# A change to a kernel

A Trainium2 kernel in raw Bass. Each change is traced through the code before it is run; then its result is given, and at the end why.

## The inputs

From the reference program:

~~~python
D_MODEL = 1024
BATCH = 1
SEQ = 512
DEPTH = 2
N_A_LAYERS = DEPTH // 2
N_B_LAYERS = DEPTH - N_A_LAYERS
LRU_WIDTH = D_MODEL * 3 // 2
LRU_BLOCKS = 16
LRU_BLOCK_W = LRU_WIDTH // LRU_BLOCKS
CONV_WIDTH = 4
LRU_C = 8.0
N_Q_HEADS = 16
N_KV_HEADS = 2
GROUP = N_Q_HEADS // N_KV_HEADS
HEAD_DIM = 64
ATT_WIDTH = N_Q_HEADS * HEAD_DIM
WINDOW = 128
BLOCK = 128
EPS = 1e-6
DEPTH_2 = 1
GRID_W = 64
A_HEADS = D_MODEL // (2 * HEAD_DIM)
A_KV_HEADS = A_HEADS // 4
A_WINDOW = 128
A_BLOCK = 128
B_HEADS = D_MODEL // (2 * HEAD_DIM)
B_KH_MAX = 8
B_KW = 16
D_FF = 4 * D_MODEL
A_WIDTH = A_HEADS * HEAD_DIM
A_KV_WIDTH = A_KV_HEADS * HEAD_DIM
B_WIDTH = B_HEADS * HEAD_DIM
IN_WIDTH = A_WIDTH + 2 * A_KV_WIDTH + 3 * B_WIDTH + 2 * D_MODEL
_drawn_inputs = setup_inputs
def setup_inputs(seed=0):
    out = dict(first_inputs(seed))
    for name, value in second_inputs(seed + 1).items():
        if name != "x":
            out[name + "_2"] = value
    return out
def setup_inputs(seed=0):
    import zlib
    import numpy as np
    out = dict(_drawn_inputs(seed))
    spreads = {}
    factors = {'a_norm_g': 5.0,
     'a_gate_r_b': 8.0,
     'a_gate_i_b': 8.0,
     'kv_norm_g': 8.0,
     'k_norm_g': 8.0,
     'b_norm_g': 8.0,
     'q_norm_g': 8.0,
     'sinks': 27.527,
     'norm_mix_2': 8.0,
     'b_gate_2': 200.0,
     'sink_2': 8.0,
     'rpb_2': 43.338,
     'norm_mlp_2': 25.368,
     'norm_final_2': 22.863}
    for name, (base, spread) in spreads.items():
        noise = np.random.default_rng([zlib.crc32(name.encode()), seed]).standard_normal(out[name].shape)
        drawn = base * np.exp(spread * noise) if base else spread * noise
        out[name] = __import__('jax').numpy.asarray(drawn.astype(out[name].dtype))
    for name, factor in factors.items():
        out[name] = (out[name] * factor).astype(out[name].dtype)
    return out
~~~

## The kernel

This version passes the check below. Parts that the changes do not touch are left out, as marked.

~~~python
import concourse.bass as bass
from concourse import mybir
from contextlib import ExitStack
import numpy as np
F = mybir.dt.float32
R = mybir.dt.float32r
ACT = mybir.ActivationFunctionType
ALU = mybir.AluOpType
S = 512
D = 1024
KD = 8
# ... lines 12 to 17 stand in the diff
ROUNDS = 4
BIG = 1.0e30
LOG_AND_EXP = "natural_log_exp_and_others"
EXP_AND_TANH = "exp_and_others"
ORDER = (1, 0, 2)
CHUNKS = [3 * g + m for g in range(4) for m in ORDER]
PAR = {}
PAR_N = 0
for _n, _w in [("a_g", 8), ("kv_g", 8), ("b_g", 8), ("mix_g", 8), ("mlp_g", 8), ("fin_g", 8), ("cw", 48), ("cb", 12),
               ("br", 12), ("bi", 12), ("lam", 12), ("bg", 16), ("gq", 1), ("gk", 1), ("sinks", 16), ("sink2", 8)]:
# ... lines 28 to 37 left out
HBR, HBI, PL4, NL4, HBG, NSK, NSK2, GQ8, TMP = 0, 12, 24, 36, 48, 64, 80, 88, 96
# ... lines 39 to 42 left out
ADDS_TO = {"P1": "11", "P5": "22", "P6": "12", "P3": "12", "P7": "22", "P2": "11", "P4": "21"}
# ... lines 44 to 47 left out
    def wait_ge(self, sem, value):
        if self.had.get(id(sem), 0) < value:
            self.had[id(sem)] = value
            self.e.wait_ge(sem, value)
def merge(lanes):
    heads = []
    for n, lane in enumerate(lanes):
        tick = next(lane, None)
        if tick is not None:
            heads.append((tick, n, lane))
    while heads:
        first = min(heads, key=lambda h: (h[0], h[1]))
        heads.remove(first)
        tick = next(first[2], None)
        if tick is not None:
            heads.append((max(tick, first[0]), first[1], first[2]))
class Chunks:
# ... lines 65 to 71 stand in the diff
        b = self.at % self.ring
        self.at = b + 1
        self.bank[name], self.before[name], self.user[b] = b, self.user.get(b), name
    def take_in(self, name, b):
        self.bank[name], self.before[name], self.user[b] = b, self.user.get(b), name
    def run(self, name, k0, k1, k):
        for i in range(k0, k1):
            self.tiles.append((name, i, i == k - 1))
        if k1 == k:
# ... lines 81 to 90 stand in the diff
            for s in range(2):
                self.bank["dn", r, p, s] = REGION[p][s]
        for n, p in enumerate(PARTS):
            kk = PARTS[:n].count(p)
# ... lines 95 to 97 left out
            self.unit(("form", r, p, kk), 4)
        if r == ROUNDS - 1:
            t = len(self.tiles)
            self.down_unit(r, "P4", 0, [(s, k) for s in range(2) for k in range(KH)])
            for i in range(8):
                self.unit_of.append((len(self.units) + i // 2 % 2, 2 * (i // 4) + i % 2))
            self.units += [(("form", r, "P4", 0), t, t + 5), (("form", r, "P4", 1), t + 2, t + 7)]
    def down_unit(self, r, p, kk, steps):
        for s, k in steps:
# ... lines 107 to 109 left out
            self.tiles.append((name, k, k == KH - 1))
            if k == KH - 1:
                self.end[name] = len(self.tiles) - 1
                self.n_dve += 1
                self.added[name] = self.last_add.get((ADDS_TO[p], s), 0)
# ... lines 115 to 134 stand in the diff
        for name in names:
            self.run(name, 0, ks, k)
        for name in names:
            self.run(name, ks, k, k)
    def one(self, name, k):
        self.take(name)
# ... lines 141 to 145 left out
def gemm_plan():
    ch = Chunks()
    for g in range(4):
# ... lines 149 to 153 left out
        if g == 0:
            for c in range(3):
                ch.take(("conv", c))
            for k in range(KD):
                for c in range(3):
                    ch.run(("conv", c), k, k + 1, KD)
        else:
            for c in range(3 * g, 3 * g + 3):
                ch.one(("conv", c), KD)
        if g == 2:
            ch.take_in(("wa", 1), 6)
        if g > 1:
            ch.run(("wa", 1), 3 * g - 6, 3 * g - 3, 12)
# ... lines 167 to 172 stand in the diff
        ch.run(("wa", j), 0 if j > 1 else 6, 9, 12)
    for j in range(6):
# ... lines 175 to 180 stand in the diff
        ch.one(("bq", c), KD)
    ch.one(("kv", 1), KD)
    ch.ring = 2
    for c in range(4, 16):
        ch.one(("bq", c), KD)
    ch.ring = 3
    ch.group([("wb", j) for j in range(3)], KD, 4)
    ch.ring = 7
    for j in range(3, KD):
        ch.one(("wb", j), KD)
    ch.ring = 3
# ... lines 192 to 207 left out
    ch.ring = 7
# ... lines 209 to 228 left out
def build(nc, xT, wst, par, cst, nbias, wdn, fin, out):
    ctx = ExitStack()
    with ctx:
# ... lines 232 to 237 left out
        ch = gemm_plan()
        n_tiles = len(ch.tiles)
        n_units = len(ch.units)
        ring = [v for v, u in enumerate(ch.units) if u[0][0] == "ring"]
# ... lines 242 to 244 left out
        end = ch.end
# ... lines 246 to 263 left out
        bank = [ctx.enter_context(nc.psum_tensor(f"ps{i}", [128, 512], F))[:, :] for i in range(8)]
        SB, TB, PV, NB = (3, 4), (5, 6), 7, 7
# ... lines 266 to 272 left out
        gu_a, th_a, trr = (sb(n, [128, S], F, ph)[:, :] for n in ("gu", "th", "trr"))
        tii = [sb(f"tii{i}", [128, S], F, ph)[:, :] for i in range(2)]
# ... lines 275 to 339 left out
        warm_done, tile_done, nb_done = (sem(n) for n in ("warm_done", "tile_done", "nb_done"))
# ... lines 341 to 345 left out
        exp_lam, ci_done, xsh_done, th_done, gate_read, a_done, t_done, q2_done, c_done, yh_done = (
# ... lines 347 to 377 left out
        def drvc(a, b):
            return drv[:, a:b]
        ident = C_("ident")
        lo, hi = slice(0, 64), slice(64, 128)
# ... lines 382 to 395 left out
        ev_at, last = {}, 0.0
# ... lines 397 to 407 left out
        def wait_bank(q, name):
            p = ch.before[name]
            if p is None:
                return
            if p[0] == "vt":
                q.wait_ge(v_done, V_NO[p])
            elif p[0] in ("gr", "gi"):
                q.wait_ge(gate_read, ch.frees[p][1])
            else:
                q.wait_ge(ev_done, ev_no(p))
        def unit_free(q, v):
            if v >= NHL:
                q.wait_ge(tile_done, ch.units[v - NHL][2] + 1)
# ... lines 421 to 425 left out
        def form_there(q, r, p, kk):
# ... lines 427 to 430 left out
            else:
                b, done = {"P5": (t14, t1_done), "P6": (b11, t2_done), "P7": (b12, t3_done), "P4": (t14, t4_done)}[p]
                q.wait_ge(done, n)
# ... lines 434 to 454 left out
        for m, job in enumerate(jobs):
            first = {"s": 0, "w": 16, "n": 24}[job["kind"]]
# ... lines 457 to 477 left out
        for kind in SETS:
# ... lines 479 to 485 left out
        def p_tile(m, i):
            ring = Pt1 if jobs[m]["kind"] == "s" else Pt2
            x = 4 * (m - jobs[m]["first"]) + i if jobs[m]["kind"] == "s" else 4 * (m - 16) + i
            return ring[x % len(ring)], len(ring)
        def t_tile(m, kb):
            ring = PT1 if jobs[m]["kind"] == "s" else PT2
# ... lines 492 to 505 left out
        def keys(job):
            return slice(job["k0"] * 128, (job["k0"] + job["nk"]) * 128)
        NORM_AT = [22.0, A_END + 13.2, B_END + 9.8, C_END + 9.8, 4000.0]
        SPLIT = 5
        X_AT = [-8.0, -5.0, 1.0, 1.5, 8.0, 8.5, 9.0, 9.5]
        SQ_AT = [-2.0, -1.0, 6.0, 7.0, 10.0, 11.0, 12.0, 13.0]
        UNIT_AT = {1: 4.0, 2: 8.7, 3: 16.0, 4: 23.0}
# ... lines 513 to 534 stand in the diff
            return ev_at[HEAD_CHUNKS[i]]
        def sum_tick(i):
            return head_tick(i) + (5.2 if i == 0 else 3.6 if i == 4 else 4.6 if i < SPLIT else 5.0)
        def head_bank(i):
            return bank[2 if i > 4 else TB[1] if i % 2 else PV]
        SUMS = {1: "wa", 2: "wb", 3: "wc"}
        def gate_tick(c):
            return end["gi", c] + 1.2 + 3.5 * (c % 3 > 1)
        def root_tick(g):
            return ev_at["conv", 3 * g + 3] + 1.0 if g < 3 else gate_tick(3 * g + 2) + 5.0
        def scan_tick(c):
            g, m = c // 3, c % 3
            return ev_at["silu", c + 3] + 0.3 if g < 3 else root_tick(g) + 3.5 + 3.5 * m
        def y_tick(c):
            done = [step_at["prod", m, jobs[m]["nk"] - 1] for m in (7, 15)]
            return max(ev_at["bq", 8 + c] + 2.4, done[c // 4] + 1.4 + (1.1 if c > 3 else 6.0) * (c % 4))
# ... lines 551 to 565 left out
        def _(e):
# ... lines 567 to 579 left out
            def downs():
                for r in range(ROUNDS):
                    for n, (b, quarter, kk) in enumerate([(b11, 11, 0), (b12, 12, 0), (b11, 11, 1), (b12, 12, 1),
# ... lines 583 to 586 left out
                        else:
                            q.wait_ge(tile_done, C_END)
# ... lines 589 to 609 left out
            def biases():
                for h in range(8):
# ... lines 612 to 615 left out
                    q.wait_ge(tile_done, B_END)
                    e.dma_start(bst[h % 4][:, :, :], nbias[h]).then_inc(bias_in[h % 4], 16)
            def swaps():
                yield head_tick(0) + 9.3
                q.wait_ge(qn_done, 1)
                e.dma_start(ke[1][lo, :], qu[0][hi, :]).then_inc(swap_in, 16)
                e.dma_start(ke[0][hi, :], qu[0][lo, :]).then_inc(swap_in, 16)
                yield ev_at["z", 4] + 2.0
                q.wait_ge(ev_done, ev_no(("z", 4)))
                e.dma_start(kea[lo, 1, :], gu_c[0][hi, :]).then_inc(swap_in, 16)
                e.dma_start(kea[hi, 0, :], gu_c[0][lo, :]).then_inc(swap_in, 16)
# ... lines 627 to 637 left out
        def _(e):
            q = Stream(e)
            def x_ready(s, k):
                q.wait_ge(xh_done, 8 * s + k + 1)
                q.wait_ge(xl_done, 8 * s + k + 1)
                return xgh[:, k, :], xgl[:, k, :]
            def conv_there(c):
# ... lines 645 to 667 stand in the diff
                if kind in ("conv", "silu"):
                    return x_ready(0, k)
                if kind in ("gr", "gi"):
                    return conv_there(name[1])
# ... lines 672 to 700 left out
            def down_tile(name, k, high, low, stop):
# ... lines 702 to 708 left out
                e.matmul(o, a, high, start=(k == 0 and not on), stop=False, skip_group_check=on)
                e.matmul(o, a, low, start=False, stop=False, skip_group_check=on)
                e.matmul(o, b, high, start=False, stop=stop, skip_group_check=on).then_inc(tile_done, 1)
            def gemm():
# ... lines 713 to 719 stand in the diff
                        if name[0] == "wb" and ch.bank[name] == 2:
                            q.wait_ge(qn_done, 9)
                        if name[0] == "pb" and ch.bank[name] > 2:
                            q.wait_ge(ol_done, 8)
                    q.wait_ge(hi_done, 1 if t < 3 else u + 2)
                    q.wait_ge(lo_done, 1 if t < 3 else u + 2)
                    if name[0] == "dn":
                        if k == 0 and name[1] == 0:
                            q.wait_ge(xtok_done, 4)
                            q.wait_ge(xd_done, 4)
                        half = slice(512 * (k % 2), 512 * (k % 2) + 512)
                        down_tile(name, k, wh_t[:, u % NHL, half], wl_t[:, u % NHL, half], stop)
# ... lines 732 to 739 stand in the diff
                        q.wait_ge(xh_done, 1)
                        e.matmul(o, high, xgh[:, 0, :], start=True, stop=False)
                        e.matmul(o, low, xgh[:, 0, :], start=False, stop=False)
                        q.wait_ge(xl_done, 1)
                        e.matmul(o, high, xgl[:, 0, :], start=False, stop=False).then_inc(tile_done, 1)
                        continue
                    a, b = moving(name, k)
                    e.matmul(o, high, a, start=(k == 0), stop=False)
                    e.matmul(o, high, b, start=False, stop=False)
                    e.matmul(o, low, a, start=False, stop=stop).then_inc(tile_done, 1)
# ... lines 750 to 768 left out
            def turn_x():
                for s in range(2):
# ... lines 771 to 774 left out
                    for n in (s, 2 + s):
                        for j in range(KD):
                            done = e.transpose(bank[2 * (n // 2) + j // 4][:, blk(j % 4)], xt[:, j, blk(n)], ident)
                        done.then_inc(xturn_done, 1)
            def warm_up():
                yield -60
                q.wait_ge(zero_in, 1)
                for n in (S, S, S // 2):
                    done = e.matmul(bank[6][:, 0:n], ssq[:, 0:128], ssq[:, 0:n], start=True, stop=True)
                done.then_inc(warm_done, 1)
# ... lines 785 to 800 left out
            def turn_v(name, src, tick, o):
# ... lines 802 to 807 left out
                for n in range(NBLK):
                    done = e.transpose(o[:, blk(n)], src[:, blk(n)], ident)
                done.then_inc(vturn_done, 1)
            def scores(kind):
                for m in range(*SETS[kind][:2]):
                    job = jobs[m]
                    for i in (0, 2):
# ... lines 815 to 818 left out
                        for p, r in ((0, lo), (1, hi)):
                            if kind == "s":
# ... lines 821 to 824 left out
                                own, seen = q1[r, 4 * g + a, blk(job["n"])], ke[g][r, keys(job)]
                            elif kind == "w":
# ... lines 827 to 829 left out
                                own, seen = qa[r, a, blk(job["n"])], kea[r, job["g"], keys(job)]
                            else:
# ... lines 832 to 835 left out
                                own = qb[r, c, blk(a)]
# ... lines 837 to 840 left out
                            e.matmul(score_place(m, i + p), own, seen, start=True, stop=True).then_inc(score_done, 1)
            def turns(kind):
                for m in range(*SETS[kind][:2]):
                    job = jobs[m]
                    for kb in range(job["nk"]):
# ... lines 846 to 852 left out
                        for i in range(4):
                            q.wait_ge(nrm_done, 4 * m + i + 1)
                            done = e.transpose(bank[TB[t % 2]][:, blk(i)], p_tile(m, i)[0][:, blk(kb)], ident)
                        done.then_inc(turn_done, 1)
            def prods(kind):
                for m in range(*SETS[kind][:2]):
                    job = jobs[m]
                    half = job["half"]
                    for kb in range(job["nk"]):
# ... lines 862 to 872 left out
                        first, final = kb == 0 and half == 0, kb == job["nk"] - 1 and half == 1
                        if kind == "n":
                            for i in range(2):
                                a = 2 * half + i
                                for p, r in ((0, lo), (1, hi)):
                                    h = 2 * job["c"] + p
                                    done = e.matmul(grid_block(bank[PV][r, :], a), Vb[:, key_block(a, kb), 64 * h:64 * h + 64],
                                                    src[:, blk(2 * i + p)], start=first and i == 0, stop=final and i == 1)
                        else:
                            v = V1 if kind == "s" else Va
                            g = job["g"]
                            for p, r in ((0, lo), (1, hi)):
                                done = e.matmul(bank[PV][r, 256 * half:256 * half + 256], v[:, job["k0"] + kb, 64 * g:64 * g + 64],
                                                src.rearrange("p (c h t) -> p c h t", c=2, h=2)[:, :, p, :], start=first, stop=final)
                        done.then_inc(prod_done, 1)
# ... lines 888 to 896 left out
        def _(e):
# ... lines 898 to 919 left out
            def first_high():
                for k in range(KD):
# ... lines 922 to 924 left out
                    e.activation(xgh[:, k, :], xt[:, k, :], ACT.Copy, scale=P_("a_g", k)).then_inc(xh_done, 1)
# ... lines 926 to 935 left out
            def norm(s):
# ... lines 937 to 939 left out
                if s:
                    q.wait_ge(ev_done, ev_no([("silu", 11), ("bq", 15), ("z", 33)][s - 1]))
                e.activation(rstd, bank[NB], ACT.Ln, bias=C_("eps", 0)).then_inc(ln_done, 1)
                q.wait_ge(ln_done, s + 1)
                e.activation(rstd, rstd, ACT.Exp, scale=-0.5).then_inc(rstd_done, 1)
            def copy_x():
                for s in range(2):
                    for n, h in ((s, 1), (2 + s, 0)):
                        yield UP_AT[0] + (17.5, 27.5)[s] + n // 2
                        q.wait_ge(xturn_done, 2 * s + n // 2 + 1)
                        q.wait_ge(tile_done, C_END)
                        e.activation(xtok[:, n, 512 * h:512 * h + 512], bank[2 * (n // 2) + h], ACT.Copy).then_inc(xtok_done, 1)
            def row_norms():
                for i, n in enumerate((2, 3, 0, 1)):
# ... lines 954 to 959 left out
                    e.activation(stat[:, 1, n:n + 1], stat[:, 0, n:n + 1], ACT.Identity, scale=1.0 / D, bias=C_("eps", 0)).then_inc(half_var, 1)
                for i, n in enumerate((2, 3, 0, 1)):
# ... lines 962 to 968 left out
                    e.activation(stat[:, 3, n:n + 1], stat[:, 2, n:n + 1], ACT.Ln, scale=1.0 / D, bias=stat[:, 1, n:n + 1]).then_inc(row_ln, 1)
                    q.wait_ge(row_ln, i + 1)
                    e.activation(stat[:, 3, 4 + n:5 + n], stat[:, 3, n:n + 1], ACT.Exp, scale=-0.5).then_inc(row_rstd, 1)
                    if n == 1:
                        q.wait_ge(row_rstd, i + 1)
                        q.wait_ge(gain_done, i + 1)
                        e.activation(xtok[:, n, 512:1024], xtok[:, n, 512:1024], ACT.Copy, scale=stat[:, 3, 4 + n:5 + n]).then_inc(out_act, 1)
            def conv(c):
                yield ev_at["conv", c] + 0.8
                q.wait_ge(ev_done, ev_no(("conv", c)))
                q.wait_ge(scan_done, c - 5)
                e.activation(xs[c % 6], ub[c % 2][:, 3:3 + S], ACT.Identity, scale=P_("cw", 36 + c),
                             bias=P_("cb", c)).then_inc(ci_done, 1)
                yield ev_at["conv", c] + 5.0
                q.wait_ge(conv_done[c % 2], 3 * (c // 2) + 3)
                if c >= 4:
                    q.wait_ge(tile_done, end["gi", 3 * ((c - 4) // 3) + 2] + 1)
                e.activation(xsh_t[:, c % 4, :], xs[c % 6], ACT.Copy).then_inc(xsh_done, 1)
            def silu(c):
                yield ev_at["silu", c] + 0.8
                q.wait_ge(ev_done, ev_no(("silu", c)))
                q.wait_ge(silu_done, c)
                e.activation(th_a, gu_a, ACT.Tanh, scale=0.5).then_inc(th_done, 1)
            def gate(c):
                yield gate_tick(c)
                q.wait_ge(drv_done, 24)
# ... lines 995 to 1007 stand in the diff
                q.wait_ge(yl_done, c - 2)
                e.activation(cc[c % 3], trr, ACT.Tanh, scale=drvc(PL4 + c, PL4 + c + 1), bias=drvc(PL4 + c, PL4 + c + 1)).then_inc(t_done, 1)
                yield gate_tick(c) + 3.0
# ... lines 1011 to 1013 left out
            def roots(g):
                yield root_tick(g)
                for c in range(3 * g, 3 * g + 3):
                    q.wait_ge(c2_done, c + 1)
                    e.activation(cc[c % 3], cc[c % 3], ACT.Sqrt, scale=0.25).then_inc(c_done, 1)
# ... lines 1019 to 1022 left out
            def splits(s, j):
# ... lines 1024 to 1027 left out
                if s == 1:
                    q.wait_ge(yl_done, 12)
                    e.activation(y2h[:, j, :], xt[:, j, :], ACT.Copy, scale=P_("kv_g", j)).then_inc(kvh_done, 1)
                q.wait_ge(tile_done, (0, A_X, B_X, C_X)[s])
                e.activation(xgh[:, j, :], xt[:, j, :], ACT.Copy, scale=P_(("", "b_g", "mix_g", "mlp_g")[s], j)).then_inc(xh_done, 1)
# ... lines 1033 to 1059 left out
            def norm_high(s):
                yield NORM_AT[s] - 2.2
                q.wait_ge(sum_done, 4 + 8 * s)
                q.wait_ge(tile_done, (A_END, B_END, C_END)[s - 1])
# ... lines 1064 to 1068 left out
            def head_roots():
                for i in range(9):
                    yield sum_tick(i) + 1.2
                    q.wait_ge(hsum_done, i + 1)
                    e.activation(sq[i % 2], head_bank(i), ACT.Ln, bias=C_("eps", 0)).then_inc(hln_done, 1)
                    q.wait_ge(hln_done, i + 1)
                    e.activation(head_bank(i), sq[i % 2], ACT.Exp, scale=-0.5).then_inc(hrq_done, 1)
                yield sum_tick(8) + 1.3
                e.preload_act_table_set(EXP_AND_TANH)
            def copy_v(n, dst, src, tick):
                yield tick
                q.wait_ge(vturn_done, n)
                q.wait_ge(tile_done, A_END if n == 1 else B_END)
                e.activation(dst, src.rearrange("p (n c) -> p n c", n=NBLK), ACT.Copy).then_inc(v_done, 1)
            def silu_b(c):
# ... lines 1084 to 1086 left out
                e.activation(th_b[c % 2], gu_b[c % 2], ACT.Tanh, scale=0.5).then_inc(th_done, 1)
            def y_high(c):
                yield y_tick(c) + 1.0
                q.wait_ge(y2_done, c + 1)
                q.wait_ge(tile_done, end["kv", 1] + 1)
# ... lines 1092 to 1109 left out
            def turn_copies(kind):
                for m in range(*SETS[kind][:2]):
                    for kb in range(jobs[m]["nk"]):
                        t = jobs[m]["t0"] + kb
                        if t % 2:
                            yield step_at["turn", m, kb] + 0.2
                            o, ring = t_tile(m, kb)
                            q.wait_ge(turn_done, t + 1)
                            q.wait_ge(prod_done, t - ring + 1)
# ... lines 1119 to 1132 left out
            def eighth():
                yield NORM_AT[2] + 8.0
                q.wait_ge(rstd_done, 3)
                q.wait_ge(tile_done, B_END)
                e.activation(rstd8, rstd, ACT.Copy, scale=0.125).then_inc(rstd8_done, 1)
            def gates_c():
                for m in range(16):
# ... lines 1140 to 1145 left out
                    e.activation(th_c[m % 2], gu_c[m % 2], ACT.Tanh, scale=0.5, bias=drvc(HBG + m, HBG + m + 1)).then_inc(gt_done, 1)
            def merged_high():
                for j in range(KD):
# ... lines 1149 to 1151 left out
                    e.activation(mh[:, j, :], mg[:, j, :], ACT.Copy, scale=0.5).then_inc(mh_done, 1)
            def ups(r, c):
                n, pair = 2 * KH * r + c, KH * r + c // 2
# ... lines 1155 to 1157 left out
                if pair > 1:
                    q.wait_ge(fh_done, form_no_((pair - 2) // KH, (pair - 2) % KH, "S"))
                    q.wait_ge(fl_done, form_no_((pair - 2) // KH, (pair - 2) % KH, "S"))
                q.wait_ge(tile_done, C_END)
                e.activation(fa[:, pair % 2, 2 * (c % 2):2 * (c % 2) + 2, :], rl[c % 2].rearrange("p (h t) -> p h t", h=2),
                             ACT.Square).then_inc(fsq_done, 1)
                if c == 2 * KH - 2:
                    yield ev_at[name] + 2.0
                    q.wait_ge(fsq_done, n + 1)
                    e.activation(fh[:, KH - 1, 0, :], fa[:, pair % 2, 1, :], ACT.Copy).then_inc(fh_done, 1)
                if c % 2:
                    yield ev_at[name] + 2.0
                    q.wait_ge(fsq_done, n + 1)
                    if r:
                        q.wait_ge(tile_done, DN_END[r - 1])
                    f0 = 1 if c == 2 * KH - 1 else 0
                    e.activation(fh[:, c // 2, f0:3, :], fa[:, pair % 2, 1 + f0:4, :], ACT.Copy).then_inc(fh_done, 1)
                    yield ev_at[name] + 4.4
                    q.wait_ge(fs_done, 4 * pair + 4)
# ... lines 1177 to 1192 left out
        def _(e):
# ... lines 1194 to 1224 left out
            def derive():
                yield -3.0
                q.wait_ge(par_in, 16)
                for o, src in ((HBR, "br"), (HBI, "bi"), (HBG, "bg")):
                    w = PAR[src][1] - PAR[src][0]
                    e.tensor_scalar(drvc(o, o + w), P_(src), 0.5, None, ALU.mult, ALU.bypass).then_inc(drv_done, 1)
                for o, src in ((NSK, "sinks"), (NSK2, "sink2")):
                    w = PAR[src][1] - PAR[src][0]
                    e.tensor_scalar(drvc(o, o + w), P_(src), -1.0, None, ALU.mult, ALU.bypass).then_inc(drv_done, 1)
# ... lines 1234 to 1239 left out
                e.tensor_scalar(drvc(GQ8, GQ8 + 8), C_("qs1"), P_("gq"), None, ALU.mult, ALU.bypass).then_inc(drv_done, 1)
# ... lines 1241 to 1262 left out
                e.tensor_scalar(drvc(PL4, PL4 + 12), s_, 4.0, None, ALU.mult, ALU.bypass).then_inc(drv_done, 1)
                e.tensor_scalar(drvc(NL4, NL4 + 12), s_, -4.0, None, ALU.mult, ALU.bypass).then_inc(drv_done, 1)
            def scaled(name, o, stage):
                q.wait_ge(tile_done, end[name] + 1)
                q.wait_ge(rstd_done, stage + 1)
                e.tensor_tensor(o, bank[ch.bank[name]], rstd, ALU.mult).then_inc(ev_done, 1)
            def conv(c):
                u, x_ = ub[c % 2], xs[c % 6]
# ... lines 1271 to 1274 left out
                for k in range(3):
# ... lines 1276 to 1278 left out
                    q.wait_ge(ev_done, ev_no(("conv", c)))
                    e.scalar_tensor_tensor(x_, u[:, k:k + S], P_("cw", 12 * k + c), x_, ALU.mult, ALU.add).then_inc(conv_done[c % 2], 1)
# ... lines 1281 to 1283 left out
                if c >= 4:
                    q.wait_ge(tile_done, end["gi", 3 * ((c - 4) // 3) + 2] + 1)
                e.tensor_tensor(xsl_t[:, c % 4, :], x_, f32(xsh_t[:, c % 4, :]), ALU.subtract).then_inc(xsl_done, 1)
            def silu(c):
                yield ev_at["silu", c]
                q.wait_ge(silu_done, c)
                scaled(("silu", c), gu_a, 0)
                yield ev_at["silu", c] + 2.0
                q.wait_ge(th_done, c + 1)
                q.wait_ge(ev_done, ev_no(("silu", c)))
                q.wait_ge(y_done, c - 2)
# ... lines 1295 to 1301 stand in the diff
                q.wait_ge(t_done, c + 1)
                q.wait_ge(q2_done, c + 1)
                e.scalar_tensor_tensor(cc[c % 3], qq[c % 2], 1.0, cc[c % 3], ALU.add, ALU.mult).then_inc(c2_done, 1)
            def scan(c):
# ... lines 1306 to 1313 left out
            def add_x(name):
                j = name[-1]
                q.wait_ge(tile_done, end[name] + 1)
# ... lines 1317 to 1331 left out
            def heads():
                for i in range(9):
                    name = HEAD_CHUNKS[i]
                    yield ev_at[name]
                    q.wait_ge(tile_done, A_END)
                    scaled(name, HEAD_U[i], 1)
            def norm_low(s):
                yield NORM_AT[s] - 1.2
                q.wait_ge(nh_done, s)
                q.wait_ge(tile_done, (A_END, B_END, C_END)[s - 1])
# ... lines 1342 to 1361 left out
            def key_copies():
                yield head_tick(0) + 9.3
                q.wait_ge(qn_done, 1)
                e.tensor_copy(ke[0][lo, :], qu[0][lo, :]).then_inc(ke_done, 1)
                e.tensor_copy(ke[1][hi, :], qu[0][hi, :]).then_inc(ke_done, 1)
# ... lines 1367 to 1377 left out
            def y_mix(c):
# ... lines 1379 to 1385 left out
                q.wait_ge(tile_done, end["kv", 1] + 1)
                e.tensor_tensor(y2l[:, c, :], sgt[:, c, :], f32(y2h[:, c, :]), ALU.subtract).then_inc(y2l_done, 1)
            def biases(kind):
                for m in range(*SETS[kind][:2]):
                    job = jobs[m]
                    w = 128 * job["nk"]
                    for i in range(4):
# ... lines 1393 to 1396 left out
                        pa, ring = p_tile(m, i)
# ... lines 1398 to 1408 left out
                        if kind == "s":
                            h = head(job, i)
                            bias = D1 if job["n"] else D1[:, 128:256]
# ... lines 1412 to 1422 left out
                        if i % 2:
                            pair = 2 * m + i // 2
# ... lines 1425 to 1438 left out
                            q.wait_ge(es1_done, es_no(pair))
                            q.wait_ge(exp_done, x + 1)
                            e.tensor_tensor(es, es, stat_(m, 1, i - 1, i + 1), ALU.add).then_inc(es2_done, 1)
                            q.wait_ge(es2_done, es_no(pair))
# ... lines 1443 to 1446 left out
            def turn_copies(kind):
                for m in range(*SETS[kind][:2]):
                    for kb in range(jobs[m]["nk"]):
                        t = jobs[m]["t0"] + kb
                        if t % 2 == 0:
                            yield step_at["turn", m, kb] + 0.2
                            o, ring = t_tile(m, kb)
                            q.wait_ge(turn_done, t + 1)
                            q.wait_ge(prod_done, t - ring + 1)
# ... lines 1456 to 1551 left out
            def pairs(r, k):
                pair = KH * r + k
# ... lines 1554 to 1589 left out
            def downs(r, p, s):
# ... lines 1591 to 1596 left out
                x_ = acc_(ADDS_TO[p], s)
                e.tensor_tensor(x_, bank[ch.bank[name]], x_, ALU.add).then_inc(ev_done, 1)
            def row_outs():
                for i, n in enumerate((2, 3, 0, 1)):
# ... lines 1601 to 1603 left out
                    x_ = xtok[:, n, 0:512]
                    e.scalar_tensor_tensor(x_, x_, stat[:, 3, 4 + n:5 + n], sq[0], ALU.mult, ALU.mult).then_inc(out_dve, 1)
# ... lines 1606 to 1618 left out
        def _(e):
            q = Stream(e)
            def zeros():
                yield -50
                e.memset(ssq, 0.0).then_inc(zero_in, 1)
                for u in ub:
                    e.memset(u[:, 0:3], 0.0).then_inc(u0_done, 1)
# ... lines 1626 to 1666 left out
            def row_gains():
# ... lines 1668 to 1672 left out
                for i, n in enumerate((2, 3, 0)):
# ... lines 1674 to 1676 left out
                    x_ = xtok[:, n, 512:1024]
                    e.tensor_scalar(x_, x_, stat[:, 3, 4 + n:5 + n], 1.0, ALU.mult, ALU.mult).then_inc(out_pool, 1)
# ... lines 1679 to 1713 left out
def constants():
    c = np.zeros((128, CST_N), np.float32)
    def put(n, v):
        c[:, CST[n][0]:CST[n][1]] = v
# ... lines 1718 to 1729 left out
def tiles(w):
    k, m = w.shape
    return w.reshape(k // 128, 128, m // 128, 128).transpose(2, 0, 1, 3)
def weight_stream(a):
    order = []
    def add(t):
        order.extend(t.reshape(-1, 128, 128))
# ... lines 1737 to 1741 left out
    conv, gate = win[:12][CHUNKS], win[12:][CHUNKS]
    full = np.zeros((2, 4, 384, 384), np.float32)
    for n, name in enumerate(("a_gate_r_w", "a_gate_i_w")):
        for b in range(16):
            j = slice(96 * (b % 4), 96 * (b % 4) + 96)
            full[n, b // 4, j, j] = a[name][0, b]
    wo = tiles(a["a_w_out"][0])[:, CHUNKS]
    for g in range(4):
        if g > 1:
            add(wo[0, 3 * g - 6:3 * g - 3])
        if g == 0:
            add(conv[:3].transpose(1, 0, 2, 3))
        else:
            add(conv[3 * g:3 * g + 3])
# ... lines 1756 to 1775 stand in the diff
    kv, bq = tiles(a["w_kv"]), tiles(a["b_w_in"][0])
    add_seq(np.stack([kv[0], bq[0]]), 2, 7)
    add(bq[1:4])
    add(kv[1])
    add(bq[4:])
    add_seq(tiles(a["b_w_out"][0]), 3, 4)
    z = tiles(a["w_in_2"][0])
# ... lines 1783 to 1802 left out
def down_weights(w):
    w = w.reshape(ROUNDS, 2, 2, 2, 128, 2, 512)
    units = []
# ... lines 1806 to 1809 left out
def params(a):
    p = np.zeros((128, PAR_N), np.float32)
    def put(n, v):
        p[:, PAR[n][0]:PAR[n][1]] = v
    def cols(v):
        return v.reshape(-1, 128).T
    put("a_g", cols(a["a_norm_g"][0]))
    put("kv_g", cols(a["kv_norm_g"]))
    put("b_g", cols(a["b_norm_g"][0]))
    put("mix_g", cols(a["norm_mix_2"][0]))
    put("mlp_g", cols(a["norm_mlp_2"][0]))
    put("fin_g", cols(a["norm_final_2"]))
# ... lines 1822 to 1828 stand in the diff
    put("gk", np.concatenate([a["k_norm_g"]] * 2)[:, None])
    put("sinks", a["sinks"][0][None, :])
    put("sink2", a["sink_2"][0][None, :])
    return p
def neighbour_bias(rpb):
    r, c = np.arange(128) // 16, np.arange(128) % 16
    e_r, e_c = np.arange(128) // 16, np.where(c < 8, c, 48 + c)
    key = np.arange(256)
    kr, kc, kb = key % 128 // 16, key % 16, key // 128
    full = np.full((8, 128, 2, 256), -BIG, np.float32)
    for n, (qr, qc, ck) in enumerate(((r, 8 + c, 16 * kb + kc), (e_r, e_c, 48 * kb + kc))):
        dr, dc = kr[None, :] - qr[:, None] + 7, ck[None, :] - qc[:, None] + 15
        first = np.clip(qc - 8, 0, 48)[:, None]
# ... lines 1842 to 1865 left out
~~~

## The check

Each version is built for the chip and then run in the instruction-level simulator with its race detector on. The run must end, and the outputs must be finite and agree with the reference within bounds. A version can fail by a data race, a semaphore race, a deadlock, NaN or inf, wrong values, a read of memory that it has not written, or a refusal by the build. The simulator fills memory that was never written with NaN and refuses most reads of bytes that still belong to an earlier tile. The race detector takes semaphore waits and drains, with what follows from them, as order. Queue order serves between TensorE's matmuls and transposes, except in the row-tile case below; on another engine it does not order a compute instruction's write after an earlier compute instruction's read, whatever the distance. It also counts as data races, when nothing orders them, two engines on one PSUM bank and 32-partition quadrant, reads included; two matmuls from different row tiles of one tiling mode into one bank and quadrant; and two Pool instructions in which different Q7 cores both read or both write the same 16 partitions, the cores being counted from each operand's start partition. A wait on an engine's compute instruction covers its earlier compute instructions. Most reads of SBUF or PSUM bytes last written under another tensor's name are refused, padding included.

## Change 1, to the kernel above

~~~diff
--- before.py
+++ after.py
@@ -12,6 +12,7 @@
 LW = 1536
 NBLK = 4
 UT = 8
+SHORT = 4
 NRAW = 3
 NHL = 4
 KH = 4
@@ -65,7 +66,7 @@
     def __init__(self):
         self.tiles, self.of, self.bank, self.frees, self.evicted, self.before = [], [], {}, {}, {}, {}
         self.end, self.ring, self.at, self.n_dve, self.n_act, self.user = {}, 7, 0, 0, 0, {}
-        self.at_over = {}
+        self.at_pair = {}
         self.units, self.unit_of = [], []
         self.added, self.last_add = {}, {}
     def take(self, name):
@@ -81,10 +82,12 @@
             self.end[name] = len(self.tiles) - 1
             self.n_dve += 1
             self.frees[name] = ("dve", self.n_dve)
-    def unit(self, kind, size):
-        for first in range(len(self.unit_of), len(self.tiles), size):
-            for s in range(size):
-                self.unit_of.append((len(self.units), s))
+    def unit(self, kind, size, n=None):
+        stop = len(self.unit_of) + n if n else len(self.tiles)
+        while len(self.unit_of) < stop:
+            first = len(self.unit_of)
+            size = min(size, stop - first)
+            self.unit_of += [(len(self.units), s) for s in range(size)]
             self.units.append((kind, first, first + size - 1))
     def downs(self, r):
         for p in REGION:
@@ -115,20 +118,28 @@
                 self.last_add[ADDS_TO[p], s] = self.n_dve
                 self.frees[name] = ("dve", self.n_dve)
     def gates(self, g):
-        c = 3 * g
-        for own, over in (([("gr", c), ("gi", c)], 2), ([("gr", c + 1), ("gr", c + 2)], 0), ([], 3), ([("gi", c + 1), ("gi", c + 2)], 1)):
-            for name in own:
-                self.take(name)
-                self.tiles.append((name, 0, False))
-            if over == 2:
-                self.at_over[g] = len(self.tiles)
-            self.tiles.append((("over", g, over), 1, False))
-            for name in own or [("gr", c), ("gi", c)]:
-                self.end[name] = len(self.tiles) - 1
-        for m in range(c, c + 3):
-            for kind in ("gr", "gi"):
-                self.n_act += 1
-                self.frees[kind, m] = ("act", self.n_act)
+        middle, low, high = 3 * g, 3 * g + 1, 3 * g + 2
+        self.pair(g, 0, opens=(("gr", middle), ("gi", middle)))
+        self.full(low, "gr")
+        self.full(high, "gi")
+        self.pair(g, 1, closes=(middle,))
+        self.pair(g, 2, closes=(low, high))
+        for c in (middle, low, high):
+            self.n_act += 4
+            self.frees["gr", c] = ("act", self.n_act - 1)
+            self.frees["gi", c] = ("act", self.n_act)
+    def full(self, c, alone):
+        for kind in ("gr", "gi"):
+            self.take((kind, c))
+            self.tiles.append(((kind, c), 0, kind == alone))
+    def pair(self, g, n, opens=(), closes=()):
+        for name in opens:
+            self.take(name)
+        if n == 0:
+            self.at_pair[g] = len(self.tiles)
+        self.tiles.append((("pair", g, n), 0 if opens else 1, False))
+        for c in closes:
+            self.end["gr", c] = self.end["gi", c] = len(self.tiles) - 1
     def group(self, names, k, ks):
         for name in names:
             self.take(name)
@@ -167,6 +178,7 @@
         for c in range(3 * g, 3 * g + 3):
             ch.one(("silu", c), KD)
         ch.gates(g)
+    ch.unit(("ring",), UT)
     for j in range(6):
         if j > 1:
             ch.take(("wa", j))
@@ -175,6 +187,7 @@
         ch.run(("wa", j), 9, 12, 12)
     for j in range(6, KD):
         ch.one(("wa", j), 12)
+    ch.unit(("ring",), SHORT, SHORT)
     ch.ring, ch.at = 3, 1
     ch.group([("kv", 0), ("bq", 0)], KD, 7)
     for c in range(1, 4):
@@ -513,22 +526,26 @@
         LOW_AFTER = {u: 1.6 for u in range(1, 5)}
         LOW_AFTER[2] = 0.5
         for g in range(4):
-            places = [end["silu", c] for c in range(3 * g, 3 * g + 3)] + [end["silu", 3 * g + 2] + 8]
+            ends = [end["silu", c] for c in range(3 * g, 3 * g + 3)] + [end["silu", 3 * g + 2] + 8]
+            taps = [ev_at["conv", c] + 2.0 for c in range(3 * g, 3 * g + 3)]
             if g == 0:
-                places = [end["conv", 2]] + places
+                places = [end["conv", 2]] + ends
+            elif g == 1:
+                places = [end["conv", 3]] + taps[1:] + ends
+            elif g == 2:
+                places = [end["conv", 6] - 3] + taps + ends
             else:
-                taps = [ev_at["conv", c] + 2.0 for c in range(3 * g, 3 * g + 3)]
-                places = [end["conv", 3 * g] - (3 if g > 1 else 0)] + taps + places[g < 2:]
+                places = taps + ends
             for tick in places:
                 UNIT_AT[len(UNIT_AT) + 1] = tick
                 LOW_AFTER[len(UNIT_AT)] = 1.75
         for u in range(len(UNIT_AT) + 1, n_units):
             if u < form_no[0, "P1", 0]:
-                UNIT_AT[u] = max(8.0 * u - 20.0, UNIT_AT[u - 1] + 5.0)
+                UNIT_AT[u] = max(ch.units[u][1] - 20.0, UNIT_AT[u - 1] + 5.0)
             else:
                 late = {("P5", 1): 3.2, ("P4", 1): -1.5}.get(ch.units[u][0][2:], 0.0)
                 UNIT_AT[u] = max(ch.units[u - NHL][2] + 2.0 + late, UNIT_AT[u - 1] + 3.2)
-        UNIT_AT[50] += 1.5
+        UNIT_AT[49] += 1.5
         HEAD_CHUNKS = [("kv", 0), ("bq", 0), ("bq", 1), ("bq", 2), ("bq", 3), ("bq", 4), ("bq", 5), ("bq", 6), ("bq", 7)]
         HEAD_U = [qu[0]] + [q1[:, c, :] for c in range(8)]
         def head_tick(i):
@@ -645,23 +662,24 @@
                 q.wait_ge(xsh_done, c + 1)
                 q.wait_ge(xsl_done, c + 1)
                 return xsh_t[:, c % 4, :], xsl_t[:, c % 4, :]
-            def gates_over(g, n, high, low):
-                c = 3 * g
-                if n < 2:
-                    kind = ("gr", "gi")[n]
-                    bits = [(lo, c, (kind, c + 1)), (hi, c, (kind, c + 2))]
+            def gates_pair(g, n, high, low):
+                middle, below, above = 3 * g, 3 * g + 1, 3 * g + 2
+                if n == 0:
+                    bits = [(lo, middle, ("gr", middle)), (hi, middle, ("gi", middle))]
+                    for rows, k, name in bits:
+                        wait_bank(q, name)
+                elif n == 1:
+                    bits = [(slice(96, 128), below, ("gr", middle)), (slice(0, 32), above, ("gi", middle))]
+                    q.wait_ge(tile_done, ch.at_pair[g] + 1)
                 else:
-                    names = [("gr", c), ("gi", c)]
-                    bits = [(slice(96, 128), c + 1, names[n - 2]), (slice(0, 32), c + 2, names[3 - n])]
-                if n == 3:
-                    q.wait_ge(tile_done, ch.at_over[g] + 1)
+                    bits = [(lo, middle, ("gi", below)), (hi, middle, ("gr", above))]
                 bits = [(rows, *conv_there(k), bank[ch.bank[name]]) for rows, k, name in bits]
                 for rows, a, b, o in bits:
-                    e.matmul(o, high[rows], a[rows], start=False, stop=False)
+                    e.matmul(o, high[rows], a[rows], start=(n == 0), stop=False)
                 for rows, a, b, o in bits:
                     e.matmul(o, high[rows], b[rows], start=False, stop=False)
                 for rows, a, b, o in bits:
-                    done = e.matmul(o, low[rows], a[rows], start=False, stop=(n != 2))
+                    done = e.matmul(o, low[rows], a[rows], start=False, stop=(n != 0))
                 done.then_inc(tile_done, 1)
             def moving(name, k):
                 kind = name[0]
@@ -713,7 +731,7 @@
                 for t, (name, k, stop) in enumerate(ch.tiles):
                     yield float(t)
                     u, s = ch.unit_of[t]
-                    if k == 0:
+                    if k == 0 and name[0] != "pair":
                         wait_bank(q, name)
                         if name == ("wa", 0):
                             q.wait_ge(rstd_done, 1)
@@ -732,8 +750,8 @@
                         continue
                     high = wh_t[:, u % NHL, blk(s)]
                     low = wl_t[:, u % NHL, blk(s)]
-                    if name[0] == "over":
-                        gates_over(name[1], name[2], high, low)
+                    if name[0] == "pair":
+                        gates_pair(name[1], name[2], high, low)
                         continue
                     o = bank[ch.bank[name]]
                     if t == 0:
@@ -995,13 +1013,16 @@
                 q.wait_ge(tile_done, end["gr", c] + 1)
                 q.wait_ge(a_done, c)
                 q.wait_ge(t_done, c)
-                e.activation(trr, bank[ch.bank["gr", c]], ACT.Tanh, scale=0.5, bias=drvc(HBR + c, HBR + c + 1)).then_inc(gate_read, 1)
-                q.wait_ge(tile_done, end["gi", c] + 1)
+                x_, y_ = bank[ch.bank["gr", c]], bank[ch.bank["gi", c]]
+                t_ = tii[c % 2]
+                r_, i_ = drvc(HBR + c, HBR + c + 1), drvc(HBI + c, HBI + c + 1)
+                e.activation(trr[lo, :], x_[lo, :], ACT.Tanh, scale=0.5, bias=r_[lo, :]).then_inc(gate_read, 1)
+                e.activation(trr[hi, :], y_[hi, :], ACT.Tanh, scale=0.5, bias=r_[hi, :]).then_inc(gate_read, 1)
                 q.wait_ge(ix_done, c - 1)
-                e.activation(tii[c % 2], bank[ch.bank["gi", c]], ACT.Tanh, scale=0.5,
-                             bias=drvc(HBI + c, HBI + c + 1)).then_inc(gate_read, 1)
+                e.activation(t_[lo, :], x_[hi, :], ACT.Tanh, scale=0.5, bias=i_[hi, :]).then_inc(gate_read, 1)
+                e.activation(t_[hi, :], y_[lo, :], ACT.Tanh, scale=0.5, bias=i_[lo, :]).then_inc(gate_read, 1)
                 yield gate_tick(c) + 1.5
-                q.wait_ge(gate_read, 2 * c + 1)
+                q.wait_ge(gate_read, 4 * c + 2)
                 q.wait_ge(scan_done, c - 2)
                 e.activation(aa[c % 3], trr, ACT.Exp, scale=drvc(NL4 + c, NL4 + c + 1), bias=drvc(NL4 + c, NL4 + c + 1)).then_inc(a_done, 1)
                 q.wait_ge(yh_done, c - 2)
@@ -1295,7 +1316,7 @@
                 e.scalar_tensor_tensor(sg[c % 3], th_a, 1.0, gu_a, ALU.add, ALU.mult).then_inc(silu_done, 1)
             def gate(c):
                 yield gate_tick(c) + 2.0
-                q.wait_ge(gate_read, 2 * c + 2)
+                q.wait_ge(gate_read, 4 * c + 4)
                 q.wait_ge(xsl_done, c + 1)
                 e.scalar_tensor_tensor(xs[c % 6], tii[c % 2], 1.0, xs[c % 6], ALU.add, ALU.mult).then_inc(ix_done, 1)
                 yield gate_tick(c) + 4.0
@@ -1756,20 +1777,23 @@
         if g > 1:
             add(wo[1, 3 * g - 6:3 * g - 3])
         add(gate[3 * g:3 * g + 3])
-        add(full[:, g, 128:256, 128:256])
-        over = np.zeros((2, 128, 128), np.float32)
-        for n in range(2):
-            over[n, 96:128] = full[n, g, 96:128, 128:256]
-            over[n, 0:32] = full[1 - n, g, 256:288, 128:256]
-        add(over[:1])
-        for n in range(2):
-            f = full[n, g]
-            add(f[None, 0:128, 0:128])
-            add(f[None, 256:384, 256:384])
-            add(np.concatenate([f[128:192, 0:128], f[192:256, 256:384]])[None])
-            if n == 0:
-                add(over[1:])
-    add(wo[:2, 6:9])
+        def r_i(rows, first):
+            return np.concatenate([full[n, g, rows, first:first + 64] for n in (0, 1)], axis=1)
+        def i_r(rows, first):
+            return np.concatenate([full[n, g, rows, first:first + 64] for n in (1, 0)], axis=1)
+        pairs = np.zeros((3, 128, 128), np.float32)
+        pairs[0, 0:64], pairs[0, 64:128] = r_i(slice(128, 192), 128), i_r(slice(192, 256), 192)
+        pairs[1, 96:128], pairs[1, 0:32] = r_i(slice(96, 128), 128), i_r(slice(256, 288), 192)
+        pairs[2, 0:64], pairs[2, 64:128] = i_r(slice(128, 192), 64), r_i(slice(192, 256), 256)
+        add(pairs[0:1])
+        add(np.stack([r_i(slice(0, 128), 0), i_r(slice(0, 128), 64)]))
+        add(np.stack([r_i(slice(256, 384), 256), i_r(slice(256, 384), 320)]))
+        add(pairs[1:2])
+        add(pairs[2:3])
+    rest = wo[:2, 6:9].reshape(-1, 128, 128)
+    add(rest[:SHORT])
+    add(np.zeros((UT - SHORT, 128, 128), np.float32))
+    add(rest[SHORT:])
     add(wo[2:6, :9])
     add(wo[:6, 9:])
     add(wo[6:])
@@ -1822,7 +1846,7 @@
     put("cw", np.concatenate([cols(t)[:, CHUNKS] for t in a["a_conv_w"][0]], axis=1))
     put("cb", cols(a["a_conv_b"][0])[:, CHUNKS])
     put("br", cols(a["a_gate_r_b"][0])[:, CHUNKS])
-    put("bi", cols(a["a_gate_i_b"][0])[:, CHUNKS])
+    put("bi", np.roll(cols(a["a_gate_i_b"][0])[:, CHUNKS], 64, axis=0))
     put("lam", cols(a["a_lambda"][0])[:, CHUNKS])
     put("bg", cols(a["b_gate_2"][0]))
     put("gq", np.concatenate([a["q_norm_g"][0]] * 2)[:, None])
~~~

### Trace

1. The hunks, in order.
- `SHORT = 4` is new, and `at_over` becomes `at_pair`.
- `unit` gains a count `n` and may shorten a unit.
- `gates` goes from 10 tiles per group to 7. It sets `end`, `frees` (`n_act += 4` per chunk) and the bank order.
- `gemm_plan` closes units after group 3, then adds one unit of 4.
- `UNIT_AT` and `LOW_AFTER` are rebuilt, and index 50 becomes 49.
- `gates_over` becomes `gates_pair`: row-tiled matmuls on the gr and gi banks.
- `gemm` skips `wait_bank` for `pair`.
- ScalarE `gate` makes four half-partition Tanh reads; `gate_read` thresholds become `4 * c + 2` and `4 * c + 4`.
- The weight stream is repacked with four zero tiles, and `bi` is rolled by 64.

2. Do tiles and weights agree? Per group the tiles are pair 0, gr/gi of low, gr/gi of high, pair 1, pair 2: 7. The weights add 1 + 2 + 2 + 1 + 1 = 7, in that order. For low, the gr bank gets `r_i(slice(0, 128), 0)`, which is r 0..63 then i 0..63; the gi bank gets i 64..127 then r 64..127. The 96-wide blocks make low outputs 96..127 need middle rows 128..191. `pairs[2, 0:64] = i_r(slice(128, 192), 64)` into `("gi", below)` supplies them. Middle outputs 128..191 need low rows 96..127, and 192..255 need high rows 256..287; pair 1 gives both. High outputs 256..287 need middle rows 192..255, from the second half of pair 2. The numbers close.

3. Do the readers match? r low half is `x_[lo]`, r high half `y_[hi]`, i low half `x_[hi]`, i high half `y_[lo]`. The i bias is taken at the input's partitions, `i_[hi]` for channels 0..63, and the roll puts original rows 0..63 there. The values match. The third read is the last of the gr bank and the fourth the last of gi, which agrees with `n_act - 1` and `n_act`.

4. Do start flags or row tiles collide? Pair 0 opens gr and gi of middle with `start=(n == 0)` on the first product only. The full tiles open the others through `start=(k == 0)`. Pair 0 closes nothing, and pairs 1 and 2 close theirs. The two halves of a pair go to different banks. Pair 1 reaches the gr-middle bank from rows 96..127 after pair 0 used rows 0..63, and `q.wait_ge(tile_done, ch.at_pair[g] + 1)` orders that. The PSUM page's collision between row tiles of one tiling mode is avoided between the two halves of a pair by their different banks; pair 0's tiles of 64 rows and pair 1's of 32 rows are not of one tiling mode. Pair 2 follows full-array matmuls, in TensorE order.

5. Do units stay aligned? Groups 0 and 1 have 55 tiles each. Groups 2 and 3 have 55 plus the `wa` runs, which for slots 0..5 of two columns make 12 in all. 220 + 12 = 232 = 29 units of 8. The next unit holds 4 of the 6 `rest` tiles, padded with 4 zero tiles. Total tiles drop by 12 and 4 sit in a short unit, so the rest stays a multiple of 8, with one unit fewer: 50 to 49 agrees.

6. Are unit ticks workable? `UNIT_AT` holds 4 + 5 + 7 + 8 + 7 = 31 entries. Unit 5 at tick 23 needs tile 15; unit 10 at 62 needs tile 55; unit 17 at 117 needs 111; unit 28 at 208 needs 199; unit 31 at 232 needs 223. Each tick lies after the tile it waits for and before its own first tile. Closed.

7. What did the new `end` do to `gate_tick`? Let pair 1 be tile t. `closes=(middle,)` sets the middle's end to t; `closes=(low, high)` sets t + 1. `gate_tick` is `end["gi", c] + 1.2 + 3.5 * (c % 3 > 1)`, so middle is at t + 1.2, low at t + 2.2, high at t + 5.7. Before, over 3 was followed by two gi tiles and over 1, so low came 3.0 after middle. Now it comes 1.0 after.

8. Does the gap matter on ScalarE? Section one of `gate(c)` emits `q.wait_ge(a_done, c)` and `q.wait_ge(t_done, c)`. Section two, after `yield gate_tick(c) + 1.5`, emits the Exp with `.then_inc(a_done, 1)` and the Tanh with `t_done`. For c = 0 section two is at t + 2.7; for c = 1 section one is at t + 2.2. With each `gate(c)` as its own lane, `merge` takes the smaller tick. ScalarE would get "a_done >= 1" before the only printed instruction that makes it 1. That queue is strict FIFO by the TensorE page, so it would wait for ever. In the old order low came at +3.0, after +1.5, and a tie with the third section went to the lower lane.

9. Are the lanes separate? The `merge` call is left out. `gate` takes c and yields three ticks, whereas work meant as one sequence loops inside its generator (`head_roots`, `row_norms`). The 3.5 offset between low and high, which share an end, just exceeds the last section's 3.0, as separate lanes need. On the other side, `max(tick, first[0])` would also serve a chained lane, which would force gate 1 behind gate 0 and remove the cycle. The printed lines lean to separate lanes without proving it.

10. Remaining places. The DVE's `gate_read` threshold `4 * c + 4` covers all four reads before `tii` is used. `xsh_t` reuse waits on `end["gi", 3g + 2]`, pair 2, the group's last gate tile. The Tanh into partitions 0..63 from 64..127 starts both operands at a quadrant boundary; the Trainium skill does not say that input and output must share a start.

11. Arithmetic, bank ownership, unit alignment and semaphore counts close. The one fault met is the compressed tick gap: ScalarE waits on `a_done` ahead of its own Exp in group 0. With separate gate lanes it is certain on every schedule; with a chained lane nothing printed fails. The forecast is a deadlock, with a substantial chance of a pass.

Verdict before the run: it deadlocks (chance of passing: 42 in 100).

### Result

The version deadlocked.

~~~text
DeadlockException: Deadlock detected!
simulate(): machine quiescent with 12 timeline(s) still parked — deadlock:
  Core 0: ACT waits for an instruction of its own.
  Core 0: ACT is stuck at I-6632 (EventSemaphore, just before kernel.py:1019): a_done (Sem152) is 0 and must be >= 1. ACT I-6638 (Activation, kernel.py:1027) would add 1, but comes 5 instructions after this wait, on the same engine; 11 more instructions would add to it.
  Core 0: DVE is stuck at I-8639 (EventSemaphore, just before kernel.py:1321): gate_read (Sem151) is 4 and must be >= 8. ACT I-6633 (Activation, kernel.py:1019) would add 1, but comes 1 instruction after I-6632, where ACT is stuck; 43 more instructions would add to it.
  Core 0: PL is stuck at I-11022 (TensorTensor, kernel.py:1673): c_done (Sem155) is 0 and must be >= 1. ACT I-6666 (Activation, kernel.py:1039) would add 1, but comes 25 instructions after I-6632, where ACT is stuck; 11 more instructions would add to it.
  Core 0: SP is stuck at I-94 (EventSemaphore, just before kernel.py:596): hi_done (Sem141) is 11 and must be >= 12. ACT I-6663 (Activation, kernel.py:937) would add 1, but comes 22 instructions after I-6632, where ACT is stuck; 193 more instructions would add t
~~~

## Trying a fix

Step 8 found this fault. ACT's wait for `a_done` >= 1 is `gate(1)`'s, five instructions before `gate(0)`'s Exp, I-6638, and DVE's `gate_read` >= 8 is `4 * c + 4` for c = 1. The message settles step 9: the gate lanes are separate.

~~~diff
--- before.py
+++ after.py
@@ -557,5 +557,5 @@
         SUMS = {1: "wa", 2: "wb", 3: "wc"}
         def gate_tick(c):
-            return end["gi", c] + 1.2 + 3.5 * (c % 3 > 1)
+            return end["gi", c] + 1.2 + (0.0, 1.2, 3.5)[c % 3]
         def root_tick(g):
             return ev_at["conv", 3 * g + 3] + 1.0 if g < 3 else gate_tick(3 * g + 2) + 5.0
~~~

With pair 1 at tile t, the gates start at t + 1.2, t + 3.4 and t + 5.7. The second sections of the first two, at t + 2.7 and t + 4.9, precede the next start. DVE ticks stay in chunk order, and high keeps its place before `roots`. The third gate now starts before the second's third section, which its printed waits allow. A hidden fault in left-out ticks or the half-partition reads remains possible; a pass is likelier. Chance of passing: 74 in 100.

The patched version passed the check.

The pass confirms that delaying the low gate by 1.2 ticks cures the cycle; the patched version was not run on a chip. The change's tile plan stays. The patch gives up the low gate's place before the middle's second section; the low gate's first section still precedes the middle's third. The margin is 0.7 ticks past the middle's second section, so a later change to the ends could break it again. A smaller offset in `yield gate_tick(c) + 1.5` could be another place, untested.

## Why change 1 failed

In `merge` a smaller tick is emitted first, and the Trainium skill's TensorE page calls ScalarE's queue strict FIFO. A wait emitted ahead of the same queue's increment that must satisfy it therefore cannot end. Before the change, the two gi tiles and the closing tile after the middle's end supplied the distance, and no printed rule did. A chip would hang too (not run).

The trace in hindsight. The forecast was right. Step 8 decided it, using the ends that step 7 counted.

Recounted, these hold: the 232 tiles that make 29 units in step 5, the 31 `UNIT_AT` entries in step 6, and the old low offset of 3.0 in step 7.

The result settles step 9's doubt: `gate(1)` overtook `gate(0)`, so they are separate lanes. The `merge` call is left out, so step 9 rested on inference from the generator's shape. Its remark that separate lanes need an offset above the third section's 3.0 is too strict: in the patched version high starts 2.3 ticks after low, before low's third section, and the check passes. In step 6 the `taps` entries rest on `ev_at`, whose lines are left out; only five ticks were recounted.

The trace named no second fault, and the patched version showed none.

To carry over. When a change to a tile plan moves the ends from which issue ticks are computed, recompute the ticks of neighbouring lanes and check that no lane's wait is issued on an engine ahead of the same engine's instruction that must satisfy it.
